# A change to a kernel

A Trainium2 kernel in raw Bass. Each change is traced through the code before it is run; then its result is given, and at the end why.

## The inputs

From the reference program:

~~~python
D_MODEL = 1024
BATCH = 1
SEQ = 256
DEPTH = 4
CHUNK = 64
QBLOCK = 128
ROPE_THETA = 10000.0
EPS = 1e-6
N_MIXERS = 3
N_A = (DEPTH + 2) // 3
N_B = (DEPTH + 1) // 3
N_C = DEPTH // 3
A_WIDTH = D_MODEL
CONV_WIDTH = 3
B_HEADS = 16
B_HEAD_DIM = 64
B_WIDTH = B_HEADS * B_HEAD_DIM
IDX_HEADS = 8
IDX_DIM = 64
IDX_ROPE_DIM = 32
TOPK_MAX = 256
B_IN_COLS = 4 * B_WIDTH + IDX_HEADS * IDX_DIM + IDX_DIM + IDX_HEADS
C_HEADS = 16
C_Q_LORA = 384
C_KV_LORA = 256
C_NOPE = 64
C_ROPE = 32
C_V = 64
C_QK = C_NOPE + C_ROPE
C_WIDTH = C_HEADS * C_V
C_IN_COLS = C_Q_LORA + C_KV_LORA + C_ROPE + C_WIDTH
DEPTH_2 = 2
N_MIXERS_2 = 2
EXPAND = 2
D_INNER = EXPAND * D_MODEL
POOL_WINDOWS = (2, 4, 8, 16)
N_POOL_GROUPS = len(POOL_WINDOWS)
POOL_GROUP_DIM = D_INNER // N_POOL_GROUPS
SB_HEADS = 16
SB_QK_DIM = 64
SB_V_DIM = D_INNER // SB_HEADS
SB_QK_WIDTH = SB_HEADS * SB_QK_DIM
Q_BLOCK = 128
RMS_EPS = 1e-6
N_POOL_LAYERS = (DEPTH_2 + 1) // 2
N_SB_LAYERS = DEPTH_2 // 2
def setup_inputs(seed=0):
    out = dict(first_inputs(seed))
    for name, value in second_inputs(seed + 1).items():
        if name != "x":
            out[name + "_2"] = value
    return out
def setup_inputs(seed=0):
    import zlib
    import numpy as np
    out = dict(_drawn_inputs(seed))
    spreads = {}
    factors = {'b_norm': 2.781,
     'b_q_norm': 8.0,
     'b_k_norm': 8.0,
     'c_norm': 8.0,
     'c_q_lat_norm': 8.0,
     'c_kv_lat_norm': 8.0,
     'c_q_norm': 8.0,
     'c_k_norm': 8.0,
     'norm_g_2': 4.042,
     'pool_scale_2': 7.192,
     'norm_f_2': 2.712}
    for name, (base, spread) in spreads.items():
        noise = np.random.default_rng([zlib.crc32(name.encode()), seed]).standard_normal(out[name].shape)
        drawn = base * np.exp(spread * noise) if base else spread * noise
        out[name] = __import__('jax').numpy.asarray(drawn.astype(out[name].dtype))
    for name, factor in factors.items():
        out[name] = (out[name] * factor).astype(out[name].dtype)
    return out
~~~

## The kernel

This version passes the check below. Parts that the changes do not touch are left out, as marked.

~~~python
from contextlib import ExitStack
import numpy as np
import concourse.bass as bass
from concourse import mybir
F32 = mybir.dt.float32
F32R = mybir.dt.float32r
I32 = mybir.dt.int32
ACT = mybir.ActivationFunctionType
ALU = mybir.AluOpType
ds = bass.ds
P = 128
D = 1024
T = 256
NK = D // P
NT = T // P
# ... lines 16 to 21 left out
HEADS = 16
W384 = 384
# ... lines 24 to 26 left out
A0, B0, C0, A1, P0, S0, END = 0, 10, 22, 36, 46, 62, 78
# ... lines 28 to 30 left out
C_ID, C_ONE, C_TRI, C_RB, C_RI, C_SEL1, C_SEL2, C_INV = 0, 128, 256, 384, 512, 640, 671, 701
C_IROW, C_COLS = 703, 751
# ... lines 33 to 60 left out
        self.eng, self.sem, self.n, self.reg, self.per = eng, sem, 0, None, 0
    def value(self):
        return self.n if self.reg is None else self.reg * self.per + self.n
    def link(self, ins):
        self.n += 1
        ins.then_inc(self.sem, 1)
        self.eng.wait_ge(self.sem, self.value())
# ... lines 68 to 71 left out
def build(nc, a, out):
    ctx = ExitStack()
    with ctx:
# ... lines 75 to 77 left out
        def put(name, shape, dt=F32):
            n = int(np.prod(shape[1:])) * 4
            offset = base[0]
            base[0] = (offset + n + 31) // 32 * 32
            return at(name, shape, dt, offset)
# ... lines 83 to 87 left out
        xh, xl = put("xh", [P, NK, T], F32R), put("xl", [P, NK, T], F32R)
# ... lines 89 to 93 left out
        arena = put("arena", [P, 48, T])
# ... lines 95 to 106 left out
        vB = at("vB", [P, NT, 1024], F32, arena_at + 16 * tile_bytes)
# ... lines 108 to 123 left out
        cst = put("cst", [P, C_COLS])
# ... lines 125 to 127 left out
        table = put("table", [P, 2, T])
        hf = put("hf", [P, 3, 2, NT * HEADS])
        nf = put("nf", [P, NT * HEADS])
        mask = put("mask", [P, W384])
        pick = put("pick", [P, W384])
        r = put("r", [P, T])
        r2 = put("r2", [P, T])
# ... lines 135 to 141 stand in the diff
        fh = at("fh", [HEADS, T], F32R, work_at + 16 * W384)
        fl = at("fl", [HEADS, T], F32R, work_at + 20 * W384)
        fac = put("fac", [P, 6, NT * HEADS])
        fq, nfq, fk, mean, scrap, cf = (fac[:, i, :] for i in range(6))
        RR, LMEAN, LFAC, LSCR, A96, B96, KR96 = 0, 6, 10, 14, 18, 20, 22
        ident16 = put("ident16", [HEADS, HEADS], F32R)
        ytmp = put("ytmp", [P, T])
        assert base[0] <= 229344, base[0]
        acc = ctx.enter_context(nc.psum_tensor("acc", [P, 4, 512], F32))
        aux = ctx.enter_context(nc.psum_tensor("aux", [P, 4, 512], F32))
        sems = {}
        def sem(name):
            if name not in sems:
                sems[name] = ctx.enter_context(nc.semaphore(name))
            return sems[name]
# ... lines 157 to 178 left out
        TOKEN_UNITS = (B0, B0 + 2, B0 + 3, B0 + 4, B0 + 5)
        TOKEN_TILES = (32, 0, 8, 4, 12)
# ... lines 181 to 187 stand in the diff
        for u in range(C0 + 4, C0 + 8):
            shapes[u] = (2, 512)
# ... lines 190 to 197 left out
        for first in (A0 + 8, B0 + 10, C0 + 12, A1 + 8):
            shapes[first] = shapes[first + 1] = (4, 1024)
        for first in (P0 + 12, S0 + 12):
            for u in range(first, first + 4):
                shapes[u] = (4, 1024)
        def unit_shape(u):
            return shapes.get(u, (8, 512))
# ... lines 205 to 210 stand in the diff
        def free_slot(eng, u):
            eng.wait_ge(lo_ready, 2 * u - 2)
        @block.sync
        def _(sp):
            def load(u, pieces):
                if u >= 2:
                    free_slot(sp, u)
                for dst, src in pieces:
                    sp.dma_start(dst, src).then_inc(landed[u % 2], 16)
            def slot(u, k, c):
                return raw[u % 2][:, 0:k * c].rearrange("p (k c) -> p k c", k=k)
            def rows(w, k0, k, c0, c):
# ... lines 223 to 231 left out
            def conv_layer(u0, j):
# ... lines 233 to 237 left out
                def whole(dst, f, signal):
                    to = dst[:, :].rearrange("p (k c) -> p k c", k=8)
                    for s in range(4):
                        sp.dma_start(to[:, :, s * P:s * P + P], src[s][:, :, f * P:f * P + P]).then_inc(signal, 16)
                def step(b, f, guard):
                    dst = slot(b, 8, 512)
                    if guard is not None:
                        sp.wait_ge(lo_ready, guard)
                    for s in range(4):
                        sp.dma_start(dst[:, :, s * P:s * P + P], src[s][:, :, ds(f * P, P)])\
                            .then_inc(landed[b], 16)
# ... lines 249 to 255 stand in the diff
                    step(1, 3, 4)
# ... lines 257 to 259 left out
                with sp.Fori(2 if u0 == 0 else 1, 4) as i:
                    for b in range(2):
                        step(b, i * 2 + b, i * 4 + 2 * (u0 + b) - 2)
# ... lines 263 to 268 stand in the diff
                    sp.dma_start(xrow[:, t, c], a["x"][0, t * P:(t + 1) * P, c]).then_inc(sem(f"x_in{half}"), 16)
            conv_layer(A0, 0)
            w = a["b_w_in"][0]
            for n, c in enumerate((4096, 4608, 0, 1024, 512, 1536, 2048, 3072, 2560, 3584)):
# ... lines 273 to 298 left out
            for t in range(NT):
                sp.wait_ge(sem("row_ready"), t + 1)
                sp.wait_ge(sem("row_ready_v"), t + 1)
                sp.dma_start(out[0, t * P:(t + 1) * P, :], yrow[:, t, :]).then_inc(sem("stored"), 16)
            sp.wait_ge(sem("stored"), 16 * NT)
        @block.scalar
        def _(act):
            me = Chain(act, sem("act_chain"))
            A = nc.scalar.activation
            def small_inputs(first):
                rows = ((G_A, "a_norm", 16), (G_CW, "a_conv_w", 48), (G_CB, "a_conv_b", 16), (G_B, "b_norm", 8),
                        (G_C, "c_norm", 8), (G_N2, "norm_g_2", 16), (G_NF, "norm_f_2", 8),
                        (G_QL, "c_q_lat_norm", 3), (G_KVL, "c_kv_lat_norm", 2))
                for col, name, c in rows[:1] if first else rows[1:]:
                    act.dma_start(grow[col:col + c, 0, :], a[name].rearrange("(n c) -> n c", c=P))\
                        .then_inc(sem("a_norm_in" if first else "grow_in"), 16)
# ... lines 315 to 330 left out
            def split_quarter(u, q):
                if q == 0:
                    act.wait_ge(landed[u % 2], 64 * (u // 2))
                    act.wait_ge(unit_done, u - 1)
                c = half_cut(u)[1] // 4
                ins = A(whi[u % 2][:, c * q:c * q + c], raw[u % 2][:, c * q:c * q + c], ACT.Copy)
                if q % 2:
                    ins.then_inc(hi_ready, 1)
            def split(u, part=(0, 1)):
                cut, end = half_cut(u)
                if 0 in part:
                    act.wait_ge(landed[u % 2], 64 * (u // 2))
                    if u >= 2:
                        act.wait_ge(unit_done, u - 1)
                    split_half(u % 2, 0, cut)
                if 1 in part:
                    split_half(u % 2, cut, end)
# ... lines 348 to 359 left out
            def root(m):
                act.wait_ge(sem("ms_ready"), m + 1)
                A(rT[:, 2:4], rT[:, 0:2], ACT.Sqrt).then_inc(sem("sd_ready"), 1)
            def y_high(count, dst, src):
                act.wait_ge(sem("y_ready"), count)
                A(dst, src, ACT.Copy).then_inc(sem("yh_ready"), 1)
            y_count = [0]
            def conv_layer(u0, m):
                cgS, zr, sz, yA = (arena[:, n, :] for n in (10, 12, 14, 17))
                def step(b, i, j, u):
                    act.wait_ge(unit_done, u + 1)
                    A(cgS, acc_tile(b, 1), ACT.Copy).then_inc(sem("cg_ready"), 1)
                    act.wait_ge(landed[b], i * 64 + 64 * (u0 // 2 + 1))
                    third = isinstance(u, int) and u == A0
                    split_half(b, 0, SLOT // 2, third)
                    act.wait_ge(sem("zr_ready"), ky + j + 1)
                    A(sz, zr, ACT.Silu).then_inc(sem("sz_ready"), 1)
                    split_half(b, SLOT // 2, SLOT, third)
                    act.wait_ge(sem("y_ready"), y0 + j + 1)
                    A(yh[:, ds(j, 1), :], yA, ACT.Copy).then_inc(sem("yh_ready"), 1)
                y0 = y_count[0]
                ky = 0 if m == 0 else 8
                for b in range(2):
                    step(b, 0, b, u0 + b)
                with act.Fori(1, 4) as i:
                    for b in range(2):
                        step(b, i, i * 2 + b, i * 2 + (u0 + b))
                y_count[0] += 8
                split(u0 + 10)
# ... lines 389 to 403 stand in the diff
            nc.scalar.preload_act_table_set("natural_log_exp_and_others")
            def take_heads(u, rows, squares, t, gain):
                act.wait_ge(unit_done, u + 1)
                src = acc[rows, 2 * (u % 2):2 * (u % 2) + 2, :].rearrange("p b (n t) -> p (b n) t", n=2)
                A(squares, src, ACT.Square)
                A(arena[rows, t:t + 4, :], src, ACT.Copy, scale=G[rows, gain:gain + 1]).then_inc(sem("qk_raw"), 1)
# ... lines 410 to 416 left out
            def token_raw(e):
                act.wait_ge(unit_done, TOKEN_UNITS[e] + 1)
                for j in (2 * e, 2 * e + 1):
                    if j >= 4:
                        act.wait_ge(sem("turned"), j - 3)
                    A(raw_slot(j), acc[:, 2 * (TOKEN_UNITS[e] % 2) + j % 2, :], ACT.Copy, scale=rT[:, 4 + j % 2:5 + j % 2])\
                        .then_inc(sem("tok_raw"), 1)
            def token_squares(e):
                for j in (2 * e, 2 * e + 1):
                    act.wait_ge(sem("tok_raw"), j + 1)
# ... lines 427 to 429 left out
            def token_out(e):
                for j in (2 * e, 2 * e + 1):
                    act.wait_ge(sem("turned"), j + 1)
                    t0, t = TOKEN_TILES[e], j % 2
                    A(arena[:, t0:t0 + 4, t * P:t * P + P], turned_bank(j).rearrange("p (n t) -> p n t", n=4), ACT.Copy)\
                        .then_inc(sem("tok_out"), 1)
# ... lines 436 to 444 left out
            A(kif[:, :], acc[0:72, 2, 0:T], ACT.Copy).then_inc(sem("ki_flat"), 1)
# ... lines 446 to 460 left out
            for h in range(8):
# ... lines 462 to 464 left out
                A(relu[h % 2][:, :], aux[:, h % 2, 0:W384], ACT.Relu).then_inc(sem("idx_relu"), 1)
# ... lines 466 to 481 left out
            token_out(2)
# ... lines 483 to 488 stand in the diff
                    A(v[:, t, 512 * n:512 * n + 512], acc[:, 2 * s + t, :], ACT.Copy,
                      scale=rT[:, 4 + t:5 + t]).then_inc(sem("v_ready"), 1)
            values(vB, B0 + 6, 0, 0)
# ... lines 492 to 507 stand in the diff
                        A(L[:, 0:P], L[:, 0:P], ACT.Exp, bias=st[:, 0:1], scale=neg[:, i:i + 1], accum_out=st[:, 2:3])\
                            .then_inc(sem("exp_ready"), 1)
                        A(L[:, P:W384], L[:, P:W384], ACT.Exp, bias=st[:, 1:2], scale=neg[:, HEADS + i:HEADS + i + 1],
                          accum_out=st[:, 3:4]).then_inc(sem("exp_ready"), 1)
                    if 2 <= i <= HEADS + 1:
                        h = i - 2
                        act.wait_ge(sem("pt_psum"), h0 + h + 1)
                        if h >= 2:
# ... lines 516 to 525 stand in the diff
            softmax_heads(0, None)
            split(C0)
# ... lines 528 to 551 left out
            for n in range(4):
# ... lines 553 to 558 left out
                ins.then_inc(sem("v_ready"), 1)
# ... lines 560 to 581 left out
            for i, (kind, g) in enumerate(POOL_UNITS):
                if kind == "x":
                    split(P0 + i + 2)
                elif kind == "z":
                    split(P0 + i + 2)
                    act.wait_ge(sem("z_raw"), 4 + g + 1)
# ... lines 588 to 611 left out
            for i in range(HEADS + 1):
# ... lines 613 to 624 left out
                if 1 <= i <= HEADS:
# ... lines 626 to 629 left out
                    A(work[:, 4 + h % 2, :], work[:, h % 2, :], ACT.Exp).then_inc(sem("a_ready"), 1)
# ... lines 631 to 646 left out
        def _(dve):
            me = Chain(dve, sem("dve_chain"))
            V = nc.vector
            TT, TS, STT = V.tensor_tensor, V.tensor_scalar, V.scalar_tensor_tensor
# ... lines 651 to 661 left out
            def split_quarter(u, q):
                if q % 2 == 0:
                    dve.wait_ge(hi_ready, 2 * u + 1 + q // 2)
                c = half_cut(u)[1] // 4
                c = slice(c * q, c * q + c)
                ins = TT(wlo[u % 2][:, c], raw[u % 2][:, c], whi[u % 2][:, c].bitcast(F32), ALU.subtract)
                if q % 2:
                    ins.then_inc(lo_ready, 1)
            def split(u, part=(0, 1)):
                cut, end = half_cut(u)
                if 0 in part:
                    dve.wait_ge(hi_ready, 2 * u + 1)
                    split_half(u % 2, 0, cut)
                if 1 in part:
                    dve.wait_ge(hi_ready, 2 * u + 2)
                    split_half(u % 2, cut, end)
            def renorm(m, gain):
                for c in range(5):
                    if c < 4:
# ... lines 681 to 684 left out
                        elif m:
                            dve.wait_ge(unit_done, (A0, B0, C0, A1, P0, S0, END)[m])
# ... lines 687 to 732 left out
            def take(u, t, name, scale=None, s=None):
                dve.wait_ge(unit_done, u + 1)
                for c in range(2):
                    src, dst = two(acc[:, 2 * (u % 2 if s is None else s) + c, :]), arena[:, t + 2 * c:t + 2 * c + 2, :]
                    if scale is None:
                        ins = TT(dst, src, rb, ALU.mult)
                    else:
                        ins = STT(dst, src, scale, rb, ALU.mult, ALU.mult)
                ins.then_inc(sem(name), 1)
# ... lines 742 to 751 left out
            def conv_layer(u0, j2, k):
# ... lines 753 to 756 left out
                def step(b, j, u):
# ... lines 758 to 772 left out
                    TT(yA, c1, g, ALU.mult).then_inc(sem("y_ready"), 1)
# ... lines 774 to 787 left out
            def rope_sin(rows, sin, n):
# ... lines 789 to 793 left out
                TT(sin_part[rot[0] % 2][rows, 0:n, :], src, by, ALU.mult).then_inc(sem("side_used"), 1)
# ... lines 795 to 829 left out
            def token_turn(e):
                for j in (2 * e, 2 * e + 1):
                    t, n = j % 2, 16 if e == 0 else 32
                    dve.wait_ge(sem("tok_raw"), j + 1)
# ... lines 834 to 846 left out
            def half_mean(g):
                dve.wait_ge(sem("square_used"), 4 * g + 4)
                TS(half_heads(0, g), half_heads(0, g), 1 / 64, EPS, ALU.mult, ALU.add).then_inc(sem("hmB_ready"), 1)
            def half_factor(g):
# ... lines 851 to 855 left out
                TS(nq, q, -1.0, None, ALU.mult).then_inc(sem("hfB_ready"), 1)
# ... lines 857 to 895 left out
            def top64(lo, hi):
# ... lines 897 to 901 left out
                TS(pick[:, lo:hi], s, (HIDDEN + TAKEN) / 2, NEG, ALU.is_gt, ALU.mult).then_inc(sem("picked"), 1)
# ... lines 903 to 908 left out
            top64(P, W384)
            split(B0 + 7, (0,))
            token_turn(4)
            token_sums(4)
# ... lines 913 to 918 stand in the diff
                dve.wait_ge(sem("yl_ready"), gate_n[0])
                TT(ytmp[:, :], o, arena[:, z0 + t, :], ALU.mult).then_inc(sem("y_ready"), 1)
                gate_n[0] += 1
            gate_n = [8]
            def softmax_heads(layer, bias, z0, last_out):
# ... lines 924 to 939 stand in the diff
                        me.link(ins)
                        by = f.rearrange("p (t h) -> p h t", t=NT)[:, i, :]
                        TT(st[:, 0:2], st[:, 0:2], by, ALU.mult).then_inc(sem("logits"), 1)
                    if 1 <= i <= HEADS:
                        h = i - 1
                        dve.wait_ge(sem("exp_ready"), 2 * (h0 + h) + 2)
                        L, st = logit_buf(h)
                        me.link(V.reciprocal(st[:, 2:4], st[:, 2:4]))
# ... lines 948 to 955 stand in the diff
                    if layer == 1 and 5 <= i < 9:
                        split_quarter(last_out, i - 5)
# ... lines 958 to 977 left out
            TS(arena[K4, 39, :], arena[K4, 38, :], G[K4, G_CK:G_CK + 1], None, ALU.mult).then_inc(sem("krg"), 1)
# ... lines 979 to 983 left out
            TS(cf[:, LMEAN:LMEAN + 4], cf[:, LMEAN:LMEAN + 4], EPS, None, ALU.add).then_inc(sem("lms_ready"), 1)
# ... lines 985 to 1041 left out
            def pool_y_low(g):
                dve.wait_ge(sem("yh_ready"), 32 + g + 1)
                rows = slice(4 * (g % 2), 4 * (g % 2) + 4)
# ... lines 1045 to 1047 left out
            for i, (kind, g) in enumerate(POOL_UNITS):
# ... lines 1049 to 1057 left out
                elif kind == "z":
# ... lines 1059 to 1064 left out
                    ins.then_inc(sem("z_raw"), 1)
                else:
# ... lines 1067 to 1071 left out
                    ins.then_inc(sem("y_ready"), 1)
# ... lines 1073 to 1092 left out
            for i in range(HEADS + 3):
                if 1 <= i <= HEADS:
# ... lines 1095 to 1097 left out
                    STT(l, work[:, h % 2, :], 0.0, l, ALU.max, ALU.add).then_inc(sem("sp_ready"), 1)
                if i < HEADS:
# ... lines 1100 to 1102 left out
                    TT(work[:, i % 2, :], aux[:, i % 2, 0:W384], mask[:, :], ALU.add).then_inc(sem("zs_ready"), 1)
# ... lines 1104 to 1114 left out
                if i >= 3:
# ... lines 1116 to 1119 left out
                    TT(ytmp[:, :], acc[:, h % 2, 0:T], arena[:, 32 + h, :], ALU.mult).then_inc(sem("y_ready"), 1)
# ... lines 1121 to 1133 left out
        def _(pool):
            TT, TS = nc.gpsimd.tensor_tensor, nc.gpsimd.tensor_scalar
# ... lines 1136 to 1150 left out
            def conv_layer(k):
                cgS, u0t, zr, bgr, sz, c1, g, yA = (arena[:, n, :] for n in (10, 11, 12, 13, 14, 15, 16, 17))
                if k == 1:
                    pool.wait_ge(sem("x_ready"), 13)
                    pool.dma_start(count[:, :], a["counts"].broadcast_to([P, 4 * T])).then_inc(sem("count_in"), 16)
                me.link(nc.gpsimd.memset(upad[:, 0:2], 0.0))
                pool.wait_ge(sem("r2_ready"), k + 1)
                y0 = yl_n[0]
                with pool.Fori(0, 8) as j:
                    pool.wait_ge(sem("u0_ready"), j + (8 * k + 1))
                    TT(upad[:, 2:T + 2], u0t, r2[:, :], ALU.mult).then_inc(sem("u_ready"), 1)
                    pool.wait_ge(sem("acc_free"), j + (8 * k + 1))
                    pool.wait_ge(sem("sz_ready"), j + (8 * k + 1))
                    TT(g, bgr, sz, ALU.mult).then_inc(sem("gate_ready"), 1)
                    pool.wait_ge(sem("yh_ready"), j + (y0 + 1))
                    TT(yl[:, ds(j, 1), :], yA, yh[:, ds(j, 1), :].bitcast(F32), ALU.subtract)\
# ... lines 1167 to 1174 stand in the diff
                    w_ = turned(s)
                    me.link(TS(k_, ang, float(1 / (2 * np.pi)), quarter, ALU.mult, ALU.add))
                    me.link(TS(k_, k_, MAGIC, None, ALU.add))
                    me.link(TS(k_, k_, MAGIC, None, ALU.subtract))
                    src = ang
                    for part in TWO_PI:
                        me.link(TS(part_, k_, -part, None, ALU.mult))
                        me.link(TT(w_, src, part_, ALU.add))
                        src = w_
                    if quarter:
                        me.link(TS(w_, w_, float(np.pi / 2), None, ALU.add))
                    TS(w_, w_, -PI_SAFE, PI_SAFE, ALU.max, ALU.min).then_inc(sem("angle_ready"), 1)
# ... lines 1187 to 1190 left out
                TT(arena[:, 0, :], arena[:, 0, :], arena[:, 1, :], ALU.add).then_inc(sem("sq_sum"), 1)
            for t in range(NT):
# ... lines 1193 to 1200 stand in the diff
            TS(gain_b[:, 2:4, :], gain_b[:, 0:2, :], -1.0, None, ALU.mult).then_inc(sem("gain_neg"), 1)
            pool.wait_ge(sem("gain_neg"), 1)
            pool.wait_ge(sem("trig_ready"), 2)
            cosB, sinB, cosI, sinI = trig[:, 0, :, 0:32], trig[:, 1, :, 0:32], trig[:, 0, :, 32:48], trig[:, 1, :, 32:48]
            for n in range(2):
                for half in range(2):
                    c, other = slice(32 * half, 32 * half + 32), slice(32 - 32 * half, 64 - 32 * half)
# ... lines 1208 to 1210 left out
            for half in range(2):
                c = slice(16 * half, 16 * half + 16)
# ... lines 1213 to 1218 stand in the diff
                e, t = j // 2, j % 2
                pool.wait_ge(sem("tok_turn"), j + 1)
# ... lines 1221 to 1239 left out
            def rope(tiles, cos, rows, use):
# ... lines 1241 to 1245 left out
                TT(tiles, tiles, sin_part[n % 2][rows, 0:tiles.shape[1], :], ALU.add).then_inc(sem("rope_done"), 1)
                rope_n[0] += 1
            ALL, K4, Q4 = slice(0, P), slice(64, 96), slice(0, 96)
            def y_parts(hi, lo):
                pool.wait_ge(sem("y_ready"), yl_n[0] + 1)
                nc.gpsimd.tensor_copy(hi, ytmp[:, :]).then_inc(sem("yh_ready"), 1)
                y_low(lo, ytmp[:, :], hi)
# ... lines 1253 to 1258 stand in the diff
            pool.wait_ge(sem("rope_done"), 1)
            nc.gpsimd.tensor_copy(arena[K4, 16:32, :], arena[K4, 39:40, :].broadcast_to([32, 16, T]))\
                .then_inc(sem("kr_spread"), 1)
            for n in range(8):
                rope(arena[K4, 2 * n:2 * n + 2, :], table[:, 0, :], K4, 1 + n + (4 if n >= 6 else 0))
# ... lines 1264 to 1296 left out
        def _(pe):
            def mm(out_, lhsT, rhs, start, stop=False):
                return nc.tensor.matmul(out_, lhsT, rhs, start=start, stop=stop, skip_group_check=True)
# ... lines 1300 to 1306 left out
            def unit(u, tiles, h, l, before=None, k0=0, first=True, part=None):
                K, C = unit_shape(u)
                wh, wl = w_view(u, K, C)
                ka, kn = part or (0, K)
                for k in range(ka, ka + kn):
                    if u < 2 and k % 4 == 0:
                        pe.wait_ge(sem("first_lo"), 2 * u + k // 4 + 1)
                    if u < 2 and k % 4 == 2:
                        pe.wait_ge(lo_ready, 2 * u + k // 4 + 1)
                    if u >= 2 and k == 0:
                        pe.wait_ge(lo_ready, 2 * u + 1)
                    if u >= 2 and k == (K + 1) // 2:
                        pe.wait_ge(lo_ready, 2 * u + 2)
                    if before:
                        before(k)
                    for n, (o, c, m) in enumerate(tiles):
                        ins = three(o, wh[:, k, c:c + m], wl[:, k, c:c + m], h[:, k0 + k, :], l[:, k0 + k, :],
                                    first and k == 0 and n % 2 == 0)
                if ka + kn == K:
                    ins.then_inc(unit_done, 1)
            def in_tiles(s):
                return [(acc_tile(s, n), P * n, P) for n in range(4)]
            def x_wait(m):
                def before(k):
                    pe.wait_ge(sem("xl_ready"), 8 * m + k + 1)
                    if k == 6 and m == 0:
                        transpose_parameters()
                        pe.wait_ge(sem("cst_in"), 16)
# ... lines 1335 to 1355 left out
            def out_unit(u, k0, h, l, wait, first):
                unit(u, [(aux_tile(n), P * n, P) for n in range(NK)], h, l, wait, k0=k0, first=first)
# ... lines 1358 to 1388 left out
            def conv_layer(u0, m, k, y0):
                unit(u0, in_tiles(0), xh, xl, x_wait(m))
                square_sums(m)
                unit(u0 + 1, in_tiles(1), xh, xl, spread_late(m))
                whv, wlv = zip(*(w_view(b, 8, 512) for b in range(2)))
                with pe.Fori(1, 4) as i:
                    for b in range(2):
                        pe.wait_ge(sem("acc_free"), i * 2 + (8 * k + b - 1))
                        for kt in range(8):
                            if kt in (0, 4):
                                pe.wait_ge(lo_ready, i * 4 + (2 * (u0 + b) + 1 + kt // 4))
                            for n in range(4):
                                ins = three(acc_tile(b, n), whv[b][:, kt, P * n:P * n + P],
                                            wlv[b][:, kt, P * n:P * n + P], xh[:, kt, :], xl[:, kt, :],
                                            kt == 0 and n % 2 == 0)
                        ins.then_inc(unit_done, 1)
                out_pair(u0 + 8, y0)
            conv_layer(A0, 0, 0, 0)
            def token_unit(u, before=None, part=(0, 8)):
                k_, c_ = unit_shape(u)
                wh, wl = w_view(u, k_, c_)
                for k in range(part[0], part[0] + part[1]):
                    if k in (0, 4):
                        pe.wait_ge(lo_ready, 2 * u + 1 + k // 4)
                    if before:
                        before(k)
                    for t in range(NT):
                        tok = slice(t * P, t * P + P)
                        ins = three(acc[:, 2 * (u % 2) + t, 0:c_], xh[:, k, tok], xl[:, k, tok], wh[:, k, :],
                                    wl[:, k, :], k == 0)
                if sum(part) == 8:
                    ins.then_inc(unit_done, 1)
            def turn_tokens(e):
                for j in (2 * e, 2 * e + 1):
# ... lines 1423 to 1425 left out
                        pe.wait_ge(sem("tok_out"), j if j >= 9 else j - 1)
                    for n in range(4):
                        ins = nc.tensor.transpose(o[:, P * n:P * n + P], raw_slot(j)[:, P * n:P * n + P], ident)
                    ins.then_inc(sem("turned"), 1)
# ... lines 1430 to 1434 left out
            token_unit(B0, x_wait(1))
# ... lines 1436 to 1476 left out
            def taken(name, count):
                pe.wait_ge(sem(name), count)
# ... lines 1479 to 1495 left out
            def index_scores(h):
# ... lines 1497 to 1501 left out
                t, rows = 32 + h // 2, slice(64 * (h % 2), 64 * (h % 2) + 64)
                o = aux[:, h % 2, :]
                mm(o[:, 0:P], arena[rows, t, 0:P], arena[rows, 36, 0:P], True)
                mm(o[:, P:W384], arena[rows, t, P:T], arena[rows, 36, :], True).then_inc(sem("idx_s"), 1)
            def turn_at(at):
                def before(k):
                    if k in at:
                        turn_tokens(at[k])
                return before
            taken("tok_raw", 2)
            token_unit(B0 + 2, ki_rows)
            taken("ki_raw", 2)
            token_unit(B0 + 3, ki_turn)
            taken("tok_raw", 4)
            token_unit(B0 + 4, index_scores)
# ... lines 1517 to 1523 stand in the diff
                    if k in (0, 4):
                        pe.wait_ge(lo_ready, 2 * u + 1 + k // 4)
                    for t in range(NT):
                        tok = slice(t * P, t * P + P)
                        ins = three(acc[:, 2 * s + t, :], xh[:, k, tok], xl[:, k, tok], wh[:, k, :],
                                    wl[:, k, :], k == 0)
# ... lines 1530 to 1551 stand in the diff
                    pe.wait_ge(lo_ready, 2 * (B0 + 10) + 1 + k // 2)
                pe.wait_ge(sem("yl_ready"), 8 + k + 1)
                for n in range(4):
                    c = slice(512 * half + P * n, 512 * half + P * n + P)
                    ins = three(sparse_out_tile(4 * half + n), wh[:, k, c], wl[:, k, c], yh[:, k, :], yl[:, k, :],
                                k == 0 and n % 2 == 0)
                if k == 3 and half == 1:
                    ins.then_inc(unit_done, 1)
# ... lines 1560 to 1582 stand in the diff
                                pe.wait_ge(sem("pt_ready"), h - 1)
                            for n in range(3):
                                ins = nc.tensor.transpose(aux[:, 2 + h % 2, n * P:n * P + P],
# ... lines 1586 to 1607 stand in the diff
                u = B0 + 11
                wh, wl = w_view(u, 4, 1024)
                pe.wait_ge(lo_ready, 2 * u + 2)
                pe.wait_ge(sem("yl_ready"), 16)
                for n in range(NK):
                    c = slice(P * n, P * n + P)
# ... lines 1614 to 1618 left out
            def softmax_heads(layer, q, k, v):
                h0 = HEADS * layer
                for i in range(HEADS + 3):
                    if i < HEADS:
                        if i >= 2:
                            pe.wait_ge(sem("logits"), h0 + i - 1)
                        o, qh, kh = aux[:, i % 2, :], q(i), k(i)
                        mm(o[:, 0:P], qh[:, 0:P], kh[:, 0:P], True)
                        mm(o[:, P:W384], qh[:, P:T], kh, True).then_inc(sem("s_psum"), 1)
                    if 2 <= i <= HEADS + 1:
                        h = i - 2
                        pe.wait_ge(sem("p_ready"), h0 + h + 1)
                        if h >= 2:
                            pe.wait_ge(sem("pt_ready"), h0 + h - 1)
# ... lines 1633 to 1635 left out
                        ins.then_inc(sem("pt_psum"), 1)
                    if i >= 3:
                        h = i - 3
                        t, rows = h // 2, slice(64 * (h % 2), 64 * (h % 2) + 64)
                        pe.wait_ge(sem("pt_ready"), h0 + h + 1)
                        if h >= 4 and h % 2 == 0:
                            pe.wait_ge(sem("y_ready"), 8 + 8 * layer + t - 1)
                        o, PT = acc[rows, t % 2, :], work[:, 2 + h % 2, :]
                        mm(o[:, 0:T], v[:, 0, 64 * h:64 * h + 64], PT[:, 0:T], True)
                        mm(o[:, P:T], v[:, 1, 64 * h:64 * h + 64], PT[:, T:W384], False).then_inc(sem("pv_done"), 1)
# ... lines 1646 to 1650 left out
            unit(C0, in_tiles(0), xh, xl, x_wait(2))
# ... lines 1652 to 1751 left out
            unit(S0, in_tiles(0), xh, xl, x_wait(5))
# ... lines 1753 to 1763 left out
            for i in range(HEADS + 2):
                if i < HEADS:
# ... lines 1766 to 1769 left out
                    mm(o[:, T:W384], kh[:, P:T], qh[:, P:T], True).then_inc(sem("z_psum"), 1)
                if 1 <= i <= HEADS:
# ... lines 1772 to 1775 left out
                    o, sp = aux[:, 2 + h % 2, :], work[:, 2 + h % 2, :]
                    mm(o[:, 0:T], tri, sp[:, 0:T], True)
                    mm(o[:, P:T], ones, sp[:, T:W384], False)
                    mm(o[:, T:W384], tri, sp[:, T:W384], False).then_inc(sem("c_psum"), 1)
# ... lines 1780 to 1788 left out
                if i >= 2:
                    h = i - 2
                    pe.wait_ge(sem("a_ready"), h + 1)
                    pe.wait_ge(sem("v_ready"), 8 + 2 * (h // 4 + 1))
                    if h >= 2:
                        pe.wait_ge(sem("y_ready"), 36 + h - 1)
# ... lines 1795 to 1805 left out
            pe.wait_ge(sem("y_ready"), 52)
# ... lines 1807 to 1834 left out
~~~

## The check

Each version is built for the chip and then run in the instruction-level simulator with its race detector on. The run must end, and the outputs must be finite and agree with the reference within bounds. A version can fail by a data race, a semaphore race, a deadlock, NaN or inf, wrong values, a read of memory that it has not written, or a refusal by the build. The simulator fills memory that was never written with NaN and refuses most reads of bytes that still belong to an earlier tile.

## Change 1, to the kernel above

~~~diff
--- before.py
+++ after.py
@@ -135,7 +135,7 @@
         rT = put("rT", [P, 8])
         wi = put("wi", [P, NT, 8])
         top8 = put("top8", [P, 8])
-        stat = put("stat", [P, 3, 4])
+        stat = put("stat", [P, 4, 4])
         work_at = base[0]
         work = put("work", [P, 6, W384])
         sin_part = [at(f"sin_part{i}", [P, 2, T], F32, work_at + 8 * T * i) for i in range(2)]
@@ -181,7 +181,7 @@
         def turned_bank(j):
             return aux[:, 2 + j % 2, :] if j < 8 else acc[:, 1, :]
         def logit_buf(h):
-            return work[:, (0, 1, 4)[h % 3], :], stat[:, h % 3, :]
+            return work[:, (0, 1, 4, 5)[h % 4], :], stat[:, h % 4, :]
         def aux_tile(n):
             return aux[:, n // 2, (n % 2) * T:(n % 2) * T + T]
         shapes = {B0 + 1: (8, 72), C0 + 2: (8, 160)}
@@ -205,6 +205,7 @@
         def half_cut(u):
             k, c = unit_shape(u)
             return (k + 1) // 2 * c, k * c
+        SPARSE_SPLITS = {first + q: (u, q) for first, u in ((2, B0 + 9), (8, B0 + 10), (12, B0 + 11)) for q in range(4)}
         FILLERS = (("v", 1), ("z", 1), ("z", 2), ("v", 2), ("z", 3), ("v", 3))
         FILL = [(f, 4 * half, 4) for f in range(6) for half in range(2)]
         FILLED = (2, 4, 6, 8, 10, 12)
@@ -249,7 +250,7 @@
                 if u0 == 0:
                     for k in range(8):
                         first_tile(0, k).then_inc(sem(f"first_in{k // 2}"), 16)
-                    sp.dma_start(cst[:, P:C_COLS], a["constants"][:, P:C_COLS]).then_inc(sem("cst_in"), 16)
+                    sp.dma_start(cst[:, P:C_INV], a["constants"][:, P:C_INV]).then_inc(sem("cst_in"), 16)
                     for k in range(8):
                         first_tile(1, k).then_inc(sem(f"second_in{k // 2}"), 16)
                     whole(raw_third, 2, landed[0])
@@ -263,6 +264,7 @@
                 for h in range(2):
                     plain(u0 + 8 + h, a["a_w_out"][j], 4 * h, 0)
             sp.dma_start(ident, a["constants"][:, C_ID:C_ID + P]).then_inc(sem("ident_in"), 16)
+            sp.dma_start(cst[:, C_INV:C_COLS], a["constants"][:, C_INV:C_COLS]).then_inc(sem("inv_in"), 16)
             for half in range(2):
                 c = slice(512 * half, 512 * half + 512)
                 for t in range(NT):
@@ -389,15 +391,15 @@
             renorm(0, G_A)
             for q in range(4):
                 first_quarter(1, q)
-            root(0)
             act.wait_ge(sem("angle_ready"), 2)
             for s in range(2):
                 A(trig[:, s, :, :], work[:, 2 + s, 0:96].rearrange("p (t c) -> p t c", t=NT), ACT.Sin)\
                     .then_inc(sem("trig_ready"), 1)
+            root(0)
+            conv_layer(A0, 0)
             act.wait_ge(sem("angle_ready"), 4)
             for s in range(2):
                 A(table[:, s, :], work[:, s, 0:T], ACT.Sin).then_inc(sem("table_ready"), 1)
-            conv_layer(A0, 0)
             renorm(1, G_B)
             split(B0 + 1)
             root(1)
@@ -483,6 +485,7 @@
             split(B0 + 7, (1,))
             half_root(1)
             token_out(3)
+            split(B0 + 8)
             def values(v, u, n, s):
                 act.wait_ge(unit_done, u + 1)
                 for t in range(NT):
@@ -492,16 +495,17 @@
             def silu(t, n, count):
                 act.wait_ge(sem("z_raw"), count)
                 A(arena[:, t:t + n, :], arena[:, t:t + n, :], ACT.Silu).then_inc(sem("z_ready"), 1)
+            silu(24, 4, 1)
             def softmax_heads(layer, last_out):
                 nc.scalar.preload_act_table_set("natural_log_exp_and_others")
                 h0 = HEADS * layer
                 neg = nf if layer == 0 else nfq
                 y_count[0] += 8
                 for i in range(HEADS + 2):
-                    if layer == 0 and i == 2:
+                    if layer == 0 and i == 4:
+                        values(vB, B0 + 8, 1, 1)
+                    if layer == 0 and i == 3:
                         token_out(4)
-                    if layer == 0 and i == 8:
-                        values(vB, B0 + 8, 1, 1)
                     if i < HEADS:
                         L, st = logit_buf(i)
                         act.wait_ge(sem("logits"), h0 + i + 1)
@@ -516,10 +520,10 @@
                             act.wait_ge(sem("pv_done"), h0 + h - 1)
                         A(work[:, 2 + h % 2, :], aux[:, 2 + h % 2, 0:W384], ACT.Copy)\
                             .then_inc(sem("pt_ready"), 1)
-                    if layer == 0 and i < HEADS:
-                        split_quarter(B0 + 8 + i // 4, i % 4)
-                    if layer == 0 and i in (4, 12):
-                        silu(24 if i == 4 else 28, 4, 1 if i == 4 else 2)
+                    if layer == 0 and i in SPARSE_SPLITS:
+                        split_quarter(*SPARSE_SPLITS[i])
+                    if layer == 0 and i == 11:
+                        silu(28, 4, 2)
                         nc.scalar.preload_act_table_set("natural_log_exp_and_others")
                     if layer == 1 and 3 <= i < 7:
                         split_quarter(last_out, i - 3)
@@ -913,6 +917,8 @@
             half_mean(1)
             split(B0 + 7, (1,))
             half_factor(1)
+            split(B0 + 8)
+            take(B0 + 7, 24, "z_raw")
             def gate(t, z0, o, n, gates):
                 dve.wait_ge(sem("pv_done"), n)
                 dve.wait_ge(sem("z_ready"), gates)
@@ -924,16 +930,16 @@
                 h0 = HEADS * layer
                 f = fqB if layer == 0 else fq
                 for i in range(HEADS + 4):
-                    if layer == 0 and i in (4, 12):
-                        take(B0 + (7 if i == 4 else 9), 24 if i == 4 else 28, "z_raw")
+                    if layer == 0 and i == 10:
+                        take(B0 + 9, 28, "z_raw")
                     if layer == 0 and i >= 5 and i % 2:
                         t = (i - 5) // 2
                         gate(t, z0, acc[:, 0, T * (t % 2):T * (t % 2) + T], h0 + 2 * t + 2, 1 + t // 4)
                     if i < HEADS:
                         (L, st), S = logit_buf(i), aux[:, i % 2, :]
                         dve.wait_ge(sem("s_psum"), h0 + i + 1)
-                        if i >= 3:
-                            dve.wait_ge(sem("pt_psum"), h0 + i - 2)
+                        if i >= 4:
+                            dve.wait_ge(sem("pt_psum"), h0 + i - 3)
                         for n, (lo, hi) in enumerate(((0, P), (P, W384))):
                             ins = V.tensor_tensor_reduce(L[:, lo:hi], S[:, lo:hi], bias[:, lo:hi], -1.0, 3.0e38,
                                                          ALU.add, ALU.min, st[:, n:n + 1])
@@ -948,8 +954,8 @@
                         for n, (lo, hi) in enumerate(((0, P), (P, W384))):
                             ins = TS(L[:, lo:hi], L[:, lo:hi], st[:, 2 + n:3 + n], None, ALU.mult)
                         ins.then_inc(sem("p_ready"), 1)
-                    if layer == 0 and 2 <= i < HEADS + 2:
-                        split_quarter(B0 + 8 + (i - 2) // 4, (i - 2) % 4)
+                    if layer == 0 and i - 2 in SPARSE_SPLITS:
+                        split_quarter(*SPARSE_SPLITS[i - 2])
                     if layer == 1 and i >= 5 and i % 2:
                         t = (i - 5) // 2
                         gate(t, z0, acc[:, t % 2, 0:T], h0 + 2 * t + 2, 4)
@@ -1167,8 +1173,7 @@
                         .then_inc(sem("yl_ready"), 1)
                 yl_n[0] += 8
             pool.wait_ge(sem("pos_in"), 48)
-            pool.wait_ge(sem("cst_in"), 16)
-            me.link(nc.gpsimd.tensor_copy(arena[:, 24, :], table[:, 1, :].bitcast(I32)))
+            pool.wait_ge(sem("inv_in"), 16)
             me.link(nc.gpsimd.tensor_copy(pos_f[:, :], pos_i[:, :]))
             def angles(ang, k_, part_, turned):
                 for s, quarter in ((0, 0.25), (1, 0.0)):
@@ -1193,8 +1198,6 @@
                 me.link(TS(ang[:, 0, t, :], cst[:, C_IROW:C_IROW + 48], pos_f[:, t:t + 1], None, ALU.mult))
             angles(ang[:, 0, :, :], ang[:, 1, :, :], ang[:, 2, :, :],
                    lambda s: work[:, 2 + s, 0:96].rearrange("p (t c) -> p t c", t=NT))
-            me.link(TS(arena[:, 25, :], arena[:, 24, :], cst[:, C_INV + 1:C_INV + 2], None, ALU.mult))
-            angles(arena[:, 25, :], arena[:, 26, :], arena[:, 27, :], lambda s: work[:, s, 0:T])
             def by_token(ap):
                 return ap.rearrange("p (t c) -> p t c", t=1).broadcast_to([P, NT, ap.shape[1]])
             pool.wait_ge(sem("gain_in"), 32)
@@ -1213,6 +1216,9 @@
                 nc.gpsimd.tensor_copy(idx_tab[:, 0, :, c], cosI).then_inc(sem("tab_ready"), 1)
                 TS(idx_tab[:, 1, :, c], sinI, 1.0 if half else -1.0, None, ALU.mult).then_inc(sem("tab_ready"), 1)
             conv_layer(0)
+            me.link(nc.gpsimd.tensor_copy(arena[:, 24, :], table[:, 1, :].bitcast(I32)))
+            me.link(TS(arena[:, 25, :], arena[:, 24, :], cst[:, C_INV + 1:C_INV + 2], None, ALU.mult))
+            angles(arena[:, 25, :], arena[:, 26, :], arena[:, 27, :], lambda s: work[:, s, 0:T])
             token_squares(1)
             pool.wait_ge(sem("tab_ready"), 12)
             def token_rope(j):
@@ -1253,6 +1259,7 @@
             def attention_low():
                 for t in range(NK):
                     y_parts(yh[:, t, :], yl[:, t, :])
+            pool.wait_ge(sem("turned"), 10)
             attention_low()
             token_squares(2)
             rope(arena[K4, 39:40, :], table[:, 0, :], K4, 0)
@@ -1517,7 +1524,9 @@
             taken("tok_raw", 6)
             token_unit(B0 + 5, turn_at({2: 1}))
             taken("tok_raw", 8)
-            token_unit(B0 + 6, turn_at({2: 2, 6: 3}))
+            token_unit(B0 + 6, turn_at({4: 2}))
+            taken("tok_raw", 10)
+            unit(B0 + 7, in_tiles(1), xh, xl, turn_at({4: 3}))
             def v_unit(u, s, k0=0, kn=8):
                 wh, wl = w_view(u, 8, 512)
                 for k in range(k0, k0 + kn):
@@ -1530,22 +1539,18 @@
                 if k0 + kn == 8:
                     ins.then_inc(unit_done, 1)
             def sparse_filler(f):
-                part = (2 * (f % 4), 2)
-                if f == 0:
-                    taken("tok_raw", 10)
-                if f == 4:
-                    taken("z_raw", 1)
-                if f == 8:
-                    taken("v_ready", 4)
-                if f < 12:
-                    if f // 4 == 1:
-                        v_unit(B0 + 8, 1, *part)
-                    else:
-                        unit(B0 + 7 + f // 4, in_tiles(1), xh, xl, part=part)
-                if 13 <= f < 17:
-                    if f == 13:
+                if f < 4:
+                    if f == 0:
+                        taken("z_raw", 1)
+                    v_unit(B0 + 8, 1, 2 * f, 2)
+                if 6 <= f < 10:
+                    if f == 6:
+                        taken("v_ready", 4)
+                    unit(B0 + 9, in_tiles(1), xh, xl, part=(2 * (f - 6), 2))
+                if f in (12, 13, 15, 16):
+                    if f == 12:
                         taken("z_raw", 2)
-                    sparse_out(f - 13, 0)
+                    sparse_out((12, 13, 15, 16).index(f), 0)
             def sparse_out(k, half):
                 wh, wl = w_view(B0 + 10, 4, 1024)
                 if k % 2 == 0:
@@ -1560,23 +1565,33 @@
             def sparse_out_tile(n):
                 return acc_tile(1, n) if n < 4 else aux_tile(n - 4)
             def sparse_heads(q, k, v):
-                for j in range(HEADS // 2 + 1):
+                for j in range(HEADS // 2 + 2):
                     if j < HEADS // 2:
                         if j:
                             pe.wait_ge(sem("logits"), 2 * j)
                         if j == 4:
                             taken("tok_out", 10)
-                        for c, e in ((0, P), (P, T)):
-                            for i in (2 * j, 2 * j + 1):
-                                to, keys = (c, e) if c == 0 else (P, W384), e
-                                ins = mm(aux[:, i % 2, to[0]:to[1]], q(i)[:, c:e], k(i)[:, 0:keys], True)
-                                if c:
-                                    ins.then_inc(sem("s_psum"), 1)
+                        for i in (2 * j, 2 * j + 1):
+                            mm(aux[:, i % 2, 0:P], q(i)[:, 0:P], k(i)[:, 0:P], True)
+                        for i in (2 * j, 2 * j + 1):
+                            mm(aux[:, i % 2, P:W384], q(i)[:, P:T], k(i), True).then_inc(sem("s_psum"), 1)
+                    if j >= 2:
+                        t = j - 2
+                        pe.wait_ge(sem("pt_ready"), 2 * t + 2)
+                        if t:
+                            pe.wait_ge(sem("y_ready"), 8 + t)
+                        if t in (0, 4):
+                            taken("v_ready", 2 + t // 2)
+                        for n, (c, p) in enumerate(((0, slice(0, T)), (P, slice(T, W384)))):
+                            for h in (2 * t, 2 * t + 1):
+                                o = acc[64 * (h % 2):64 * (h % 2) + 64, 0, T * (t % 2):T * (t % 2) + T]
+                                ins = mm(o[:, c:T], v[:, n, 64 * h:64 * h + 64], work[:, 2 + h % 2, p], n == 0)
+                                if n:
+                                    ins.then_inc(sem("pv_done"), 1)
                     sparse_filler(2 * j)
-                    if j == 0:
-                        taken("v_ready", 2)
+                    if j == 1:
                         turn_tokens(4)
-                    if j:
+                    if 1 <= j <= HEADS // 2:
                         for h in (2 * j - 2, 2 * j - 1):
                             pe.wait_ge(sem("p_ready"), h + 1)
                             if h >= 2:
@@ -1586,22 +1601,6 @@
                                                           logit_buf(h)[0][:, n * P:n * P + P], ident)
                             ins.then_inc(sem("pt_psum"), 1)
                     sparse_filler(2 * j + 1)
-                    if j:
-                        t = j - 1
-                        pe.wait_ge(sem("pt_ready"), 2 * t + 2)
-                        if t:
-                            pe.wait_ge(sem("y_ready"), 8 + t)
-                        if t in (0, 4):
-                            taken("v_ready", 2 + t // 2)
-                        for n in range(2):
-                            for h in (2 * t, 2 * t + 1):
-                                rows = slice(64 * (h % 2), 64 * (h % 2) + 64)
-                                o, PT = acc[rows, 0, T * (t % 2):T * (t % 2) + T], work[:, 2 + h % 2, :]
-                                if n == 0:
-                                    mm(o[:, 0:T], v[:, 0, 64 * h:64 * h + 64], PT[:, 0:T], True)
-                                else:
-                                    mm(o[:, P:T], v[:, 1, 64 * h:64 * h + 64], PT[:, T:W384], False)\
-                                        .then_inc(sem("pv_done"), 1)
             def sparse_last_out():
                 for k in range(4):
                     sparse_out(k, 1)
~~~

### Trace

1. The hunks in order.
- `stat` grows to four rows, and `logit_buf` rotates over four buffers, adding `work[:, 5, :]`.
- `SPARSE_SPLITS` maps i = 2..5, 8..11 and 12..15 to quarters of B0+9, B0+10 and B0+11.
- The constants load splits in two, with `inv_in` for columns 701..750.
- ACT: the `table` Sin moves after `conv_layer(A0, 0)`, and `root(0)` moves after the `trig` Sin. `split(B0 + 8)` and `silu(24, 4, 1)` come before the heads. `token_out(4)` goes from i == 2 to i == 3, and `values(vB, B0 + 8, 1, 1)` to i == 4.
- DVE: `split(B0 + 8)` and `take(B0 + 7, ...)` come before the heads, the second take is at i == 10, and the reuse wait is for i >= 4.
- Pool: the table angles move after the first convolution, and there is a new wait for `turned` 10.
- PE: unit B0+7 becomes whole and carries `turn_tokens(3)`. The fillers are renumbered. `turn_tokens(4)` moves from j == 0 to j == 1 and loses `taken("v_ready", 2)`. The PV matmuls move one trip later.

2. Four logit buffers. Head 4 reuses slot 0. At i = 4 DVE waits `pt_psum` >= h0 + 1, so head 0 has been transposed. At i = 15 the wait is h0 + 12, which covers head 11. PT copies use `work` slots 2 and 3, and the logits use 0, 1, 4 and 5, so they are disjoint. `fl` starts at byte 20*384, which is slot 5. Its last reader is in omitted lines, so nothing more can be said about it. `stat` grows by 16 bytes per partition. The total cannot be formed.

3. Constants. `C_INV` = 701, and `C_IROW` = 703 lies in the second load. Pool reads `C_IROW` and `C_INV + 1` only after `inv_in` >= 16, which is one DMA's full count. That is enough for both reads.

4. Moved angles. ACT reads `work` slots 0 and 1 after `angle_ready` 4, and Pool now produces counts 3 and 4 after `conv_layer(0)`. ACT also waits after its own `conv_layer(A0, 0)`. Pool's convolution waits for `sz_ready`, which ACT raises inside that layer before reaching this wait. There is no cycle here.

5. Unit B0+7. It is unit 17 and writes `acc` banks 2 and 3. `taken("tok_raw", 10)` covers the last reads of unit B0+5 in those banks. The token_raw for j = 9 needs `turned` >= 6, which `turn_at({4: 2})` gives in unit B0+6. `turn_tokens(3)` at k = 4 needs `tok_out` 5 and 6. ACT issues `token_out(2)` before `split(B0 + 7, (1,))`, so those counts do not wait on this unit's second half.

6. The new whole split. ACT's `split(B0 + 8)` comes after `token_out(3)`, and DVE's matching split after `half_factor(1)`. PE can finish B0+7 from its own two halves. DVE's `take` then meets `unit_done` >= B0+8, and filler 0 gets `z_raw` 1. This part closes.

7. Splits inside the heads. ACT at i = 2 starts B0+9 after unit B0+8 is done, which PE completes with filler 3 at j = 1. Filler 3 is after `turn_tokens(4)` and after the transposes of heads 0 and 1. ACT's quarter comes after its PT copy in trip 2, so this dependency asks that PE get through trip j = 1.

8. `turn_tokens(4)`. Does anything protect bank 1 for j = 8? `turned_bank(8)` is `acc[:, 1, :]`. `values(vB, B0 + 6, 0, 0)` reads `acc[:, 2 * s + t, :]`, which for t = 1 is the same bank, and it raises `v_ready` to 2 afterwards. The removed `taken("v_ready", 2)` was the direct wait. PE's printed waits before j = 8 are now `z_raw` 1, the B0+8 `lo_ready` counts, `logits` 2 and `tok_out` 7. ACT's part of each precedes its values copy, and `logits` 2 is raised before DVE waits for `exp_ready` 2. So the printed lines show no order for this write after read. Three lines of `turn_tokens` are omitted, but its visible wait is only on `tok_out`.

9. j = 9 in the same call. PE executes `pe.wait_ge(sem("tok_out"), j if j >= 9 else j - 1)`, hence `tok_out` >= 9. `token_out(e)` adds two per e, so count 9 is the copy of j = 8 in `token_out(4)`. Who issues it, and when? ACT does, at the head of trip i = 3.

10. ACT by hand.
- i = 0: wait `logits` 1, two Exp.
- i = 1: wait `logits` 2, two Exp.
- i = 2: wait `logits` 3. PE sent `s_psum` for heads 2 and 3 at the start of j = 1, and DVE can supply this count after `exp_ready` 2. The Exp runs. Then `2 <= i` holds with h = 0 and `act.wait_ge(sem("pt_psum"), h0 + h + 1)` asks for 1.
- i = 3, with `token_out(4)`, lies behind that wait on ACT's FIFO.

11. Who raises `pt_psum` to 1?
- Trip j = 0 makes no transposes, because the block needs `1 <= j <= HEADS // 2`.
- Trip j = 1 runs, in order, the QK matmuls for heads 2 and 3, filler 2, `turn_tokens(4)`, and only then the transposes of heads 0 and 1.
- PE is in `turn_tokens(4)` waiting for `tok_out` 9. The skill page on PSUM states that matmuls start and complete in program order, and a later transpose cannot pass an instruction wait on PE's own stream.
- ACT needs `pt_psum` 1 to reach the copy that gives `tok_out` 9. PE needs `tok_out` 9 to reach the transpose that gives `pt_psum` 1.

12. Could another line break the cycle? In the before version `token_out(4)` stood at the head of i == 2, before the `pt_psum` wait, and `turn_tokens(4)` stood at j == 0. DVE raises neither semaphore. Pool's new wait for `turned` 10 only joins the waiters. The cycle stands on every schedule.

13. Later places. PV at trip j waits `pt_ready` 2t + 2 with t = j - 2, then `y_ready` 8 + t. For t = 7, at j = 9, the wait asks 15, from the gate for pair 6. Tail trip j = 9 issues no transposes. At j = 6, filler 12 waits `z_raw` 2 from DVE's take at i == 10, which needs B0+9 finished by filler 9 at j = 4. These orders close but are never reached.

14. Weighing. The bank 1 overwrite is a lost order that a race detector could name before the stop, if no omitted wait covers it. The ACT–PE cycle rests wholly on printed lines and is certain on every schedule. The forecast is a run that stops in the first sparse heads, with PE at `tok_out` 9 and ACT at `pt_psum` 1.

Verdict before the run: it deadlocks (chance of passing: 3 in 100).

### Result

The version failed with a data race.

~~~text
PsumBankConflict: PSUM bank conflict (core 0): PE WRITE(acc) and the earlier Activation READ(acc) both use PSUM bank 1, partitions 0-31, and nothing orders them: the earlier instruction is Activation instruction #152 and engine PE is only synchronized with Activation instructions through #150.
Prior Instruction I-884 : ACT Activation out=[dt.float32@vB_77_set+1024:[[2048, 128], [1, 512]]] in=[dt.float32@acc_set+512:[[2048, 128], [1, 512]], 0, dt.float32@rT_104_set+5:[[8, 128], [1, 1]], 0] func=ActivationFunctionType.Copy  update:S[v_ready]++1
Current Instruction I-5387 :  PE Matmult wait:S[tok_out]>=7 out=[dt.float32@acc_set+512:[[2048, 128], [1, 128]]] in=[dt.float32@cst_95_set:[[751, 128], [1, 128]], dt.float32@sqy_61_set:[[4096, 128], [1, 128]]] start_tensor_calc=True stop_tensor_calc=True is_transpose=True tile_size=(128, 128) tile_position=(0, 0) 
~~~

## Trying a fix

Steps 8 and 11 found it: PE's bank 1 write at `tok_out` 7 is the j = 8 transpose, Activation #152 the t = 1 values read whose `v_ready` 2 PE no longer awaits. The deadlock behind it needs the head 0 and 1 transposes before `turn_tokens(4)`.

~~~diff
--- before.py
+++ after.py
@@ -1590,6 +1590,4 @@
                                     ins.then_inc(sem("pv_done"), 1)
                     sparse_filler(2 * j)
-                    if j == 1:
-                        turn_tokens(4)
                     if 1 <= j <= HEADS // 2:
                         for h in (2 * j - 2, 2 * j - 1):
@@ -1601,4 +1599,7 @@
                                                           logit_buf(h)[0][:, n * P:n * P + P], ident)
                             ins.then_inc(sem("pt_psum"), 1)
+                    if j == 1:
+                        taken("v_ready", 2)
+                        turn_tokens(4)
                     sparse_filler(2 * j + 1)
             def sparse_last_out():
~~~

`v_ready` 2 orders both values reads before the bank 1 writes. With `pt_psum` 2 raised first, ACT can finish trip i = 2 and issue `token_out(4)` at i = 3, which supplies `tok_out` 9. Filler 3 still completes B0+8 for `values` at i = 4. The later head waits close on paper. The remaining risk is a hidden fault in unprinted readers, such as those of `fl`, which shares work slot 5. Chance of passing: 84 in 100.

The patched version passed the check.

The run confirms that the patched order passes, though it was not run on a chip. It cures both faults and gives up turning the last tokens before the head 0 and 1 transposes. "needs the head 0 and 1 transposes before `turn_tokens(4)`" is too wide: `pt_psum` 1, from head 0, breaks the cycle. By the printed lines `p_ready` 1 already implies `v_ready` 2; neither edit was tested alone. Step 8 alone found the reported race; step 11 found the cycle.

## Why change 1 failed

The rule, from the Trainium skill's page on PSUM and from the message, is that accesses by two engines, here ACT and PE, to one bank and quadrant must be ordered. By that page a collision on trn2 ends with status 1004 and can return wrong data, so the hazard is real. Whether the two would overlap in time is not run. Before the change, `taken("v_ready", 2)` directly in front of `turn_tokens(4)` at j == 0 supplied the order.

The trace in hindsight. Step 8 found exactly this pair and the removed wait. Step 14 then put the deadlock first: the overwrite was one a race detector "could name before the stop", while the cycle was "certain on every schedule". With no omitted wait to cover it, as the message shows, the missing order is just as certain, since the detector objects to missing synchronization whatever the timing. PE also issues the j = 8 transpose before it reaches j = 9 and its `tok_out` 9 wait in the same call, so step 9's own numbers gave the ranking.

The cycle of steps 9 to 12 follows from the printed code if the left-out condition on the `tok_out` wait holds for j = 9, as the wait's own `j >= 9` arm suggests; "wholly on printed lines" in step 14 is a little too strong. The cycle was not seen in a run, because the check of the change stopped earlier. The patched version does not have it: the transposes that raise `pt_psum` come before `turn_tokens(4)`.

Step 7 is wrong. ACT's split of B0+9 waits for `unit_done` >= `u - 1` = B0+8, and unit B0+7 already supplies that count, because a finished unit u makes the count u + 1. That wait does not need unit B0+8 or trip j = 1; the PT copy before it needs only the head 0 transposes of that trip.

To carry over. When a change moves a PE write to a PSUM bank and drops the wait before it, check which remaining wait covers the last ACT or DVE access to that bank and quadrant. If a cycle is also found, compare the unordered instruction's place in the stream with the blocking wait: here the race came first.
